# A change to a kernel

A Trainium2 kernel in raw Bass. Each change is traced through the code before it is run; then its result is given, and at the end why.

## The inputs

From the reference program:

~~~python
D_MODEL = 1024
BATCH = 1
SEQ = 256
DEPTH = 2
PL_DIM = 256
N_EVEN = (DEPTH + 1) // 2
N_ODD = DEPTH // 2
CONV_A_WIDTH = D_MODEL
CONV_A_KERNEL = 3
GDN_HEADS = 8
GDN_HEAD_DIM = 128
GDN_WIDTH = GDN_HEADS * GDN_HEAD_DIM
GDN_CONV_KERNEL = 4
GDN_CHUNK = 64
HGRN_HEAD_DIM = 128
HGRN_WIDTH = 2 * D_MODEL
HGRN_HEADS = HGRN_WIDTH // HGRN_HEAD_DIM
HGRN_CHUNK = 32
EVEN_IN = 4 * CONV_A_WIDTH + 4 * GDN_WIDTH + 2 * GDN_HEADS
EVEN_MIX = CONV_A_WIDTH + GDN_WIDTH
ODD_IN = 4 * HGRN_WIDTH
ODD_MIX = HGRN_WIDTH
DEEPNORM_ALPHA = (2.0 * DEPTH) ** 0.25
DEEPNORM_BETA = (8.0 * DEPTH) ** -0.25
NORM_EPS = 1e-5
N_MIXERS = 2
N_CONV_LAYERS = (DEPTH + 1) // 2
N_ATTN_LAYERS = DEPTH // 2
N_HEADS = 16
HEAD_DIM = D_MODEL // N_HEADS
MOBA_BLOCK = 256
MOBA_TOP_K = 3
Q_CHUNK = 64
CONV_WIDTH = 31
D_FF = 4 * D_MODEL
N_MOD = 6
EPS = 1e-6
_drawn_inputs = setup_inputs
def setup_inputs(seed=0):
    out = dict(first_inputs(seed))
    for name, value in second_inputs(seed + 1).items():
        if name != "x":
            out[name + "_2"] = value
    return out
def setup_inputs(seed=0):
    import zlib
    import numpy as np
    out = dict(_drawn_inputs(seed))
    spreads = {}
    factors = {'a_log': 2.769,
     'gdn_norm_g': 8.0,
     'lower_bounds': 8.0,
     'hgrn_norm_g': 8.0,
     'conv_b_in_2': 8.0,
     'conv_dw_b_2': 8.0,
     'conv_ln_g_2': 3.021,
     'conv_ln_b_2': 8.0,
     'conv_b_out_2': 8.0,
     'attn_q_norm_g_2': 8.0,
     'attn_k_norm_g_2': 8.0}
    for name, (base, spread) in spreads.items():
        noise = np.random.default_rng([zlib.crc32(name.encode()), seed]).standard_normal(out[name].shape)
        drawn = base * np.exp(spread * noise) if base else spread * noise
        out[name] = __import__('jax').numpy.asarray(drawn.astype(out[name].dtype))
    for name, factor in factors.items():
        out[name] = (out[name] * factor).astype(out[name].dtype)
    return out
~~~

## The kernel

This version passes the check below. Parts that the changes do not touch are left out, as marked.

~~~python
import numpy as np
import concourse.bass as bass
from concourse import mybir
from contextlib import ExitStack
T = 256
NR, NS = 3, 3
BW = 16448
ALPHA = 4.0 ** 0.25
NEG = -1.0e30
COLS = [("conv_a_w", 24), ("conv_b_w", 96), ("gdn_g", 1), ("lb", 32), ("hgrn_g", 1), ("ln_g", 16), ("ln_b", 16),
        ("ada_b", 96), ("mix_g", 16), ("mlp_g", 16), ("b_in", 16), ("dw", 248), ("dw_b", 8),
        ("cln_g", 8), ("cln_b", 8), ("b_out", 8), ("qn_g", 1), ("kn_g", 1), ("wbg", 128)]
# ... lines 13 to 25 left out
def constants():
# ... lines 27 to 35 left out
    lv = [((i // (2 * s) == j // (2 * s)) & ((i // s) % 2 == 1) & ((j // s) % 2 == 0)) for s in (1, 2, 4, 8, 16, 32, 64)]
    put("gm", np.concatenate(lv, 1).astype(np.float32))
    k = np.arange(256)[None, :]
    d0 = np.where(j >= i, -(j - i).astype(np.float32), np.float32(NEG))
    d1 = np.where(j + 128 >= k, -(j + 128 - k).astype(np.float32), np.float32(NEG))
    late = np.concatenate([i // 64 == j // 64, d0, d1], 1).astype(np.float32)
# ... lines 42 to 47 stand in the diff
class Signal:
    def __init__(self, name, sem, on=None):
        self.name, self.sem, self.on, self.n = name, sem, on, 0
    def tick(self, *point, on=None, by=1):
        self.n += by
        AT[self.name, point] = self.n
        if on or self.on:
            LATEST[on or self.on] = (self.sem, self.n)
        return self.sem
# ... lines 57 to 65 left out
    def tick(self, *point, on):
        LATEST[on] = self(*point)
        return self.sem
# ... lines 69 to 72 left out
        self.pe, self.ac, self.ve, self.gp = (Signal(name + e, new(name + e), e[1:]) for e in ("_pe", "_ac", "_ve", "_gp"))
class Names:
    pass
def schedule():
    units, slots, where, bank, ada_after = [], [], {}, {}, {}
    turn = [0, 3]
    def add(key, spec, banks=1, end=None):
        if spec is not None:
            where[key] = len(slots)
            slots.append((len(units), end or (key, 1)))
            units.append(spec)
        if banks:
            bank[key] = turn[0] % turn[1]
            turn[0] += 1
    for hp in range(4):
# ... lines 88 to 98 left out
    for i, (key, spec) in enumerate(fill):
# ... lines 100 to 103 left out
    turn[1] = 3
# ... lines 105 to 113 left out
    for hp in range(8):
# ... lines 115 to 124 left out
    def mlp(i):
        for g in range(5):
            if g < 4:
                for n in range(4 * g, 4 * g + 4):
                    add(("w1", i, n), ("mlp_w1", i, 0, 256 * n))
            if g:
# ... lines 131 to 139 stand in the diff
    return units, slots, where, bank, ada_after
def program(nc, xT, wst, wad, cols, rows, crow, pT, cst, late, out, plan):
    f32, fr, i32 = mybir.dt.float32, mybir.dt.float32r, mybir.dt.int32
    ALU, ACT, AX = mybir.AluOpType, mybir.ActivationFunctionType, mybir.AxisListType
    units, slots, where, bank_of, ada_after = schedule()
# ... lines 145 to 148 left out
    ada_unit = {u: n for n, u in ada_after.values()}
    slot_of_unit = {u: p for p, (u, _) in enumerate(slots)}
    ctx = ExitStack()
    with ctx:
# ... lines 153 to 160 left out
        XH = sb("XH", [128, 8, T], fr)
        XL = sb("XL", [128, 8, T], fr)
        YH = sb("YH", [128, 16, T], fr)
        YL = sb("YL", [128, 16, T], fr)
# ... lines 165 to 170 left out
        BIG = sb("BIG", [128, BW])
        RW = sb("RW", [8, 2, T])
        EP = sb("EP", [128, 4])
        PS = [ctx.enter_context(nc.psum_tensor(f"PS{i}", [128, 512], f32)) for i in range(8)]
        S = Names()
        S.raw = [Signal(f"raw{i}", new(f"raw{i}")) for i in range(NR)]
        S.x, S.inp, S.out = Signal("x", new("x")), Signal("inp", new("inp")), Signal("out", new("out"))
        S.p, S.late = [Signal(f"p{i}", new(f"p{i}")) for i in range(2)], Signal("late", new("late"))
        S.ad = [Signal(f"ad{i}", new(f"ad{i}")) for i in range(2)]
        S.mm = Signal("mm", new("mm"), "pe")
        S.hi, S.lo = Signal("hi", new("hi"), "ac"), Signal("lo", new("lo"), "ve")
        S.ah, S.al = Signal("ah", new("ah"), "ac"), Signal("al", new("al"), "ve")
        S.ada = Signal("ada", new("ada"), "ve")
        S.zero = Signal("zero", new("zero"), "gp")
        S.bank = [Bank(f"bank{i}", new(f"bank{i}")) for i in range(8)]
        S.gate, S.qkv, S.ca, S.l2, S.gdn, S.head, S.zb = (Stage(n, new) for n in ("gate", "qkv", "ca", "l2", "gdn", "head", "zb"))
        S.res, S.norm, S.pl, S.hg, S.mod, S.conv, S.mlp, S.att = (
            Stage(n, new) for n in ("res", "norm", "pl", "hg", "mod", "conv", "mlp", "att"))
# ... lines 189 to 194 left out
        def view(off, *shape):
            n = int(np.prod(shape))
            assert off + n <= BW, (off, shape)
            v = BIG[:, off:off + n]
            if len(shape) == 2:
                v = v.rearrange("p (a b) -> p a b", a=shape[0])
            return v
# ... lines 202 to 205 left out
        def two(b):
            return PS[b][:, :].rearrange("p (a b) -> p a b", a=2)
# ... lines 208 to 214 left out
        def own(name):
            return LATEST[name]
# ... lines 217 to 221 left out
        XHL, YHL, GHL = (XH, XL), (YH, YL), (YH[:, 8:16, :], YL[:, 8:16, :])
# ... lines 223 to 226 left out
        QKV = view(0, 24, T)
# ... lines 228 to 248 left out
        ATT = [view(4096 + 512 * i, 4, 128) for i in range(2)]
        AT2 = [view(5120 + 256 * i, 2, 128) for i in range(2)]
        HV = [view(5632 + 512 * i, 2, T) for i in range(2)]
        OH = [view(6656 + 512 * i, 2, T) for i in range(2)]
# ... lines 253 to 261 left out
        BG = SM[:, 0:8]
        DG = [view(10816 + NP * 128 * i, NP, 128) for i in range(2)]
# ... lines 264 to 273 stand in the diff
        def row(x, h):
            return cs("ident", h, 1, 8).broadcast_to([8, 128])
# ... lines 276 to 279 left out
        def half(pe, key, hl, k0, n, ready=None):
            p, b = where[key], bank_of[key]
            wh, wl = (w[p % NS][:, :].rearrange("p (k n) -> p k n", k=8) for w in (WH, WL))
            if n == 0:
                pe.wait_ge(*S.lo(p))
                vacate(pe, b, key)
            o = PS[b][:, n * T:(n + 1) * T]
            for k in range(8):
                if ready and n == 0:
                    ready(k)
                h, l = wh[:, k, n * 128:(n + 1) * 128], wl[:, k, n * 128:(n + 1) * 128]
                pe.matmul(o, h, hl[0][:, k0 + k, :], start=(k == 0), stop=False)
                pe.matmul(o, h, hl[1][:, k0 + k, :], start=False, stop=False)
                t = pe.matmul(o, l, hl[0][:, k0 + k, :], start=False, stop=(k == 7))
            t.then_inc(S.mm.tick(key, n), 1)
        def half_tok(pe, key, hl, n, ready=None):
            p, b = where[key], bank_of[key]
            wh, wl = (w[p % NS][:, :].rearrange("p (k n) -> p k n", k=8) for w in (WH, WL))
            if n == 0:
                pe.wait_ge(*S.lo(p))
                vacate(pe, b, key)
            o = PS[b][:, n * T:(n + 1) * T]
            for k in range(8):
                if ready and n == 0:
                    ready(k)
                h, l = (a[:, k, n * 128:(n + 1) * 128] for a in hl)
                pe.matmul(o, h, wh[:, k, :], start=(k == 0), stop=False)
                pe.matmul(o, h, wl[:, k, :], start=False, stop=False)
                t = pe.matmul(o, l, wh[:, k, :], start=False, stop=(k == 7))
            t.then_inc(S.mm.tick(key, n), 1)
        def product(pe, key, hl, k0, ready=None):
            half(pe, key, hl, k0, 0, ready)
            half(pe, key, hl, k0, 1)
        def ramp(pe, keys, hl, k0, ready):
# ... lines 314 to 316 left out
            for k in range(8):
                ready(k)
                for key in keys:
                    b = bank_of[key]
                    wh, wl = (w[where[key] % NS][:, :].rearrange("p (k n) -> p k n", k=8) for w in (WH, WL))
                    for n in range(2):
# ... lines 323 to 327 left out
                        if k == 7:
                            t.then_inc(S.mm.tick(key, n), 1)
        def split_hi(ac, p):
            if p < len(slots):
                u = slots[p][0]
                ac.wait_ge(*S.raw[u % NR](u))
                if p >= NS:
                    ac.wait_ge(*S.mm(*slots[p - NS][1]))
                ac.activation(WH[p % NS][:, :], RAW[u % NR][:, :], ACT.Copy).then_inc(S.hi.tick(p), 1)
# ... lines 337 to 354 left out
        def evicted(key):
            return S.bank[bank_of[key]](key)
        def frees(key):
            return S.bank[bank_of[key]]
# ... lines 359 to 367 left out
        def sync_program(sp):
# ... lines 369 to 378 left out
            for n in range(4):
                sp.wait_ge(*evicted(("w2", 1, 3, n)))
# ... lines 381 to 444 left out
        def pe_group(pe, g):
# ... lines 446 to 449 left out
            for w in range(2):
                yield
                sq = view(6144 + 4096 * g + 2048 * w, 4, T)
# ... lines 453 to 563 left out
        def pe_variance(pe, L):
            vacate(pe, 6, "var", L)
            for n in range(4):
# ... lines 567 to 569 left out
                t.then_inc(S.norm.pe.tick("sq", L, n), 1)
        def pe_pl(pe, i, ns):
            p = where["pl", i]
            wh, wl = (w[p % NS][:, :].rearrange("p (k n) -> p k n", k=2) for w in (WH, WL))
            if ns[0] == 0:
                pe.wait_ge(*S.lo(p))
                pe.wait_ge(*S.al("pt", i))
            for n in ns:
# ... lines 578 to 585 left out
                t.then_inc(S.mm.tick("pl", i, n), 1)
# ... lines 587 to 611 left out
        BL = {lv: 3 + (lv + 1) % 3 for lv in range(-1, 8)}
# ... lines 613 to 633 left out
        def pe_hg_proj(pe, hp):
            if hp == 0:
                ramp(pe, [("q", 0), ("f", 0)], XHL, 0, lambda k: pe.wait_ge(*S.al("x1", k // 2)))
# ... lines 637 to 643 left out
        def pe_out_odd(pe):
            for n in range(4):
                for m in range(2):
                    half(pe, ("oc", n), YHL, 0, m, (lambda k: pe.wait_ge(*S.al("hy", k // 2))) if n == 0 else None)
# ... lines 648 to 668 left out
        def pe_taps(pe, j):
            u, b = U[j % 2], 3 + j % 2
            pe.wait_ge(*S.conv.ac("dg", j))
            pe.wait_ge(*evicted(("glu", j)))
# ... lines 673 to 676 left out
        def pe_mlp(pe, i, L):
            for g in range(5):
                if g < 4:
                    if g == 0:
                        ramp(pe, [("w1", i, 0), ("w1", i, 1)], XHL, 0, lambda k: pe.wait_ge(*S.al(L, k)))
                    for n in range(4 * g if g else 2, 4 * g + 4):
                        product(pe, ("w1", i, n), XHL, 0)
                if g:
# ... lines 685 to 692 stand in the diff
                pe.wait_ge(*S.late("in"))
            for m in range(0, 4, 2):
                b = 3 + m // 2
                vacate(pe, b, "sum", n)
                for i in range(2):
                    t = pe.matmul(PS[b][:, i * T:(i + 1) * T], ones64, sq[:, m + i, :], start=True, stop=True)
                t.then_inc(S.att.pe.tick("sum", n, m), 1)
# ... lines 700 to 702 left out
            def scores(p):
                for hh in range(2):
                    c = 4 * n + p % 2
                    q, k = AQ[64 * hh:64 * hh + 64, c, :], AQ[64 * hh:64 * hh + 64, c + 2, :]
# ... lines 707 to 720 stand in the diff
                    hc = slice(64 * (2 * p + hh), 64 * (2 * p + hh) + 64)
                    o = PS[7][64 * hh:64 * hh + 64, :]
                    pe.matmul(o[:, 0:128], AV2[:, 0, hc], pt[:, hh, 0:128], start=True, stop=True)
# ... lines 724 to 738 stand in the diff
                    bg.remove(x)
        def tensor_program(pe):
            for n in range(12):
                product(pe, ("qkv", n % 3, n // 3), XHL, 0, (lambda k: pe.wait_ge(*S.al("x", k))) if n == 0 else None)
# ... lines 743 to 757 left out
            ramp(pe, [("glu", 0), ("glu", 1)], XHL, 0, lambda k: pe.wait_ge(*S.al("r0", k)))
            half(pe, ("glu", 2), XHL, 0, 0)
            pe_taps(pe, 0)
            half(pe, ("glu", 2), XHL, 0, 1)
            pe_taps(pe, 1)
            for j in range(3, 8):
                product(pe, ("glu", j), XHL, 0)
# ... lines 765 to 768 left out
            ramp(pe, [("co", 0), ("co", 1)], XHL, 0, lambda k: pe.wait_ge(*S.al("cln", k)))
            for n in range(2, 4):
                product(pe, ("co", n), XHL, 0)
# ... lines 772 to 788 stand in the diff
            for n in range(2, 4):
                product(pe, ("ao", n), YHL, 0)
            pe_sum(pe, "r3")
            pe_mlp(pe, 1, "r3")
        def after(ac, key):
            split_hi(ac, where[key] + NS)
# ... lines 795 to 799 left out
        def ac_qkv(ac, n):
            hp, w, i = n // 3, n % 3, n % 2
            key = ("qkv", w, hp)
            b = bank_of[key]
            ac.wait_ge(*S.mm(key, 1))
# ... lines 805 to 829 left out
        def ac_fill(ac):
            for key in FILL:
# ... lines 832 to 834 left out
                if key[0] == "a1":
                    ac.wait_ge(*S.mm(key, 1))
                    if j:
                        ac.wait_ge(*evicted(("a1", j - 1)))
                    ac.activation(HS[:, 0, :], two(b)[:, 0, :], ACT.Copy).then_inc(S.ca.ac.tick("h", j), 1)
                if key[0] == "a2":
                    ac.wait_ge(*S.ca.ve("ya", j))
                    ac.activation(ZA[:, j % 2, :], two(b)[:, 1, :], ACT.Copy).then_inc(S.bank[b].tick(key, on="ac"), 1)
                    if j % 2:
# ... lines 844 to 846 left out
                        ac.activation(YH[:, j - 1:j + 1, :], YA, ACT.Copy).then_inc(S.ah.tick("ya", j // 2), 1)
                if key[0] == "zb":
                    ac.wait_ge(*S.mm(key, 1))
                    ac.activation(ZB[j], two(b), ACT.Silu).then_inc(S.bank[b].tick(key, on="ac"), 1)
                after(ac, key)
                if key[0] == "zb" and j % 2:
                    for n in (j - 1, j):
                        ac.wait_ge(*S.zb.ve(n))
                        ac.activation(YH[:, 8 + 2 * n:10 + 2 * n, :], ZB[n], ACT.Copy).then_inc(S.ah.tick("zb", n), 1)
        def ac_group(ac, g):
# ... lines 857 to 860 left out
            for w in range(2):
                j = w * 8 + 4 * g
                base = 6144 + 4096 * g + 2048 * w
                sq, rs = view(base, 4, T), view(base + 1024, 4, T)
                ac.wait_ge(*S.qkv.ac("silu", 11))
                ac.activation(sq, QKV[:, j:j + 4, :], ACT.Square).then_inc(S.l2.ac.tick("sq", g, w), 1)
                yield
                for i in range(2):
                    ac.wait_ge(*S.l2.pe(g, w, i))
                    ac.activation(rs[:, 2 * i:2 * i + 2, :], two(GB[g][i]), ACT.Ln, bias=EPS6).then_inc(S.bank[GB[g][i]].tick("l2", g, w, on="ac"), 1)
# ... lines 871 to 875 left out
                t.then_inc(S.l2.ac.tick("rs", g, w), 1)
                yield
            for c in range(2):
# ... lines 879 to 886 left out
                if c == 0:
                    ac.wait_ge(*S.gdn.pe("kv", g))
                    ac.activation(QD, grp(b1), ACT.Copy).then_inc(S.bank[b1].tick("v", g, c, on="ac"), 1)
                for s in range(1, LEVELS):
                    yield
                    if s > 1:
                        ac.wait_ge(*S.gdn.pe("yy", g, c, s))
                        ac.activation(YY, grp(b2), ACT.Copy).then_inc(S.bank[b2].tick("yy", g, c, s, on="ac"), 1)
                    ac.wait_ge(*S.gdn.pe("m", g, c, s))
                    ac.activation(PP, grp(b0), ACT.Copy).then_inc(S.bank[b0].tick("pp", g, c, s, on="ac"), 1)
# ... lines 897 to 899 left out
                ac.activation(UU, grp(b0), ACT.Copy).then_inc(S.bank[b0].tick("uu", g, c, on="ac"), 1)
# ... lines 901 to 949 left out
        def ac_layer_end(ac, i):
# ... lines 951 to 958 left out
            ac.wait_ge(*S.mm(("ob", 3) if i == 0 else ("od", 3), 1))
# ... lines 960 to 966 left out
            def sigmoid(n):
                key = ("gate", i, n)
                ac.wait_ge(*S.mm(key, 1))
                if n >= 2:
                    ac.wait_ge(*S.res.ve("gate", i, n - 2))
                ac.activation(SG[n % 2], two(bank_of[key]), ACT.Sigmoid).then_inc(frees(key).tick(key, on="ac"), 1)
            def onward(n):
                ac.wait_ge(*S.res.ve("gate", i, n))
                if i == 0:
                    ac.activation(XH[:, 2 * n:2 * n + 2, :], X[:, 2 * n:2 * n + 2, :], ACT.Copy).then_inc(S.ah.tick("x1", n), 1)
# ... lines 977 to 993 left out
        def ac_hg_proj(ac, hp):
            i = hp % 2
            for w in ("q", "f", "v", "z"):
# ... lines 997 to 1000 left out
                ac.wait_ge(*S.mm(key, 1))
# ... lines 1002 to 1026 left out
        def ac_attend(ac, hp):
# ... lines 1028 to 1033 left out
            ac.activation(HSQ, two(6), ACT.Square).then_inc(S.bank[6].tick("o", hp, on="ac"), 1)
        def ac_hg_norm(ac, hp):
# ... lines 1036 to 1039 left out
            ac.activation(HR, two(7), ACT.Ln, scale=1.0 / 128, bias=EPS5).then_inc(S.bank[7].tick("hn", hp, on="ac"), 1)
            ac.wait_ge(*own("ac"))
            ac.activation(HR, HR, ACT.Exp, scale=-0.5).then_inc(S.hg.ac.tick("rs", hp), 1)
        def ac_hg_y(ac, hp):
            ac.wait_ge(*S.hg.ve("y", hp))
            ac.activation(YH[:, 2 * hp:2 * hp + 2, :], OH[hp % 2], ACT.Copy).then_inc(S.ah.tick("hy", hp), 1)
        def ac_level_out(ac, hp, lv):
            b, at = BL[lv], ATT[hp % 2]
# ... lines 1048 to 1055 left out
            if lv == 6:
                t = ac.activation(at[0:64, :, 64:128], half_[0:64, :, :], ACT.Copy)
            if lv == 7:
                t = ac.activation(AT2[hp % 2], grp(b)[:, 0:2, :], ACT.Copy)
            t.then_inc(S.bank[b].tick("lv", hp, lv, on="ac"), 1)
        def ac_hgrn(ac):
            for _ in ac_hg_proj(ac, 0):
                pass
            for hp in range(8):
                nxt = ac_hg_proj(ac, hp + 1) if hp < 7 else ac_out_odd(ac)
                for lv in range(-1, 8):
                    if lv >= 0:
                        ac_level_out(ac, hp, lv - 1)
                    if lv < (7 if hp < 7 else 5):
                        next(nxt)
                    if hp and lv == -1:
                        ac_attend(ac, hp - 1)
                    if hp and lv == 1:
                        ac_hg_norm(ac, hp - 1)
                    if hp and lv == 2:
                        ac_hg_y(ac, hp - 1)
                ac_level_out(ac, hp, 7)
                if hp < 7:
                    next(nxt, None)
            ac_attend(ac, 7)
            next(nxt)
# ... lines 1082 to 1085 left out
            for n in range(4):
                after(ac, ("od", n))
# ... lines 1088 to 1091 left out
        def ac_diagonals(ac, j):
            for q in range(NP):
                t = ac.activation(DG[j % 2][:, q, :], cs("ident"), ACT.Copy, scale=col("dw", 31 * j + NV + q))
            t.then_inc(S.conv.ac.tick("dg", j), 1)
        def ac_conv(ac):
            for j in range(8):
                key = ("glu", j)
                ac.wait_ge(*S.mm(key, 1))
                if j >= 2:
                    ac.wait_ge(*evicted(("glu", j - 2)))
                ac.activation(SGC[j % 2], two(bank_of[key])[:, 1, :], ACT.Sigmoid, bias=col("b_in", 8 + j)).then_inc(S.conv.ac.tick("sg", j), 1)
# ... lines 1103 to 1109 left out
            for k in range(8):
# ... lines 1111 to 1113 left out
                ac.activation(XH[:, k, :], CO[:, k, :], ACT.Copy).then_inc(S.ah.tick("cln", k), 1)
        def ac_gated(ac, key, n, L):
            if L:
                if n == 3:
                    ac.preload_act_table_set(OPEN)
                ac.wait_ge(*evicted(key))
                ac_square(ac, L, n, X)
        def ac_mlp(ac, i, Lnext):
            for g in range(5):
                if g < 4:
                    for n in range(4 * g, 4 * g + 4):
                        key, o, r = ("w1", i, n), 8 * (g % 2) + 2 * (n % 4), RL[n % 2]
                        after(ac, key)
                        ac.wait_ge(*S.mm(key, 1))
                        if n >= 2:
                            ac.wait_ge(*S.al("h", i, n - 2))
                        ac.activation(r, two(bank_of[key]), ACT.Relu).then_inc(frees(key).tick(key, on="ac"), 1)
                        if g >= 2 and n % 4 == 0:
                            ac.wait_ge(*S.mm(("w2", i, g - 2, 3), 1))
                        ac.wait_ge(*S.mlp.ve("r2", i, n))
                        ac.activation(YH[:, o:o + 2, :], r, ACT.Copy).then_inc(S.ah.tick("h", i, n), 1)
                if g:
                    for n in range(4):
                        key = ("w2", i, g - 1, n)
                        if g < 4 or n < 3:
# ... lines 1139 to 1157 stand in the diff
                ac.activation(rs[:, m:m + 2, :], two(b), ACT.Ln, scale=1.0 / 64, bias=EPS6).then_inc(S.bank[b].tick("sum", n, on="ac"), 1)
            yield
            ac.wait_ge(*S.bank[4]("sum", n))
            ac.activation(rs, rs, ACT.Exp, scale=-0.5).then_inc(S.att.ac.tick("rs", n), 1)
            yield
            yield
            def rest(p):
                sc = SCB[p % 2]
                mx, rsum = (MXS[p % 2][:, a:a + 4].rearrange("p (h q) -> p h q", h=2) for a in (0, 4))
                ac.wait_ge(*S.att.ve("mx", p))
                for hh in range(2):
                    ac.activation(sc[:, hh, 0:128], sc[:, hh, 0:128], ACT.Exp, bias=mx[:, hh, 0:1], scale=0.125, accum_out=rsum[:, hh, 0:1])
# ... lines 1170 to 1192 stand in the diff
                ac.activation(XH[:, k, :], X[:, k, :], ACT.Copy).then_inc(S.ah.tick("x", k), 1)
            for p in range(NS):
# ... lines 1195 to 1216 left out
            after(ac, ("gate", 1, 3))
            ac_conv(ac)
            after(ac, ("co", 0))
            ac_gated(ac, ("co", 0), 0, "r1")
            ac_gated(ac, ("co", 1), 1, "r1")
            after(ac, ("co", 1))
            ac_gated(ac, ("co", 2), 2, "r1")
            after(ac, ("co", 2))
            ac_gated(ac, ("co", 3), 3, "r1")
            ac_rms_mod(ac, "r1", mod(0, 3))
            after(ac, ("co", 3))
# ... lines 1228 to 1244 stand in the diff
            ac_gated(ac, ("ao", 0), 0, "r3")
            ac_gated(ac, ("ao", 1), 1, "r3")
            after(ac, ("ao", 1))
            ac_gated(ac, ("ao", 2), 2, "r3")
            after(ac, ("ao", 2))
            ac_gated(ac, ("ao", 3), 3, "r3")
            ac_rms_mod(ac, "r3", mod(1, 3))
            after(ac, ("ao", 3))
            ac_mlp(ac, 1, None)
        def then(ve, key):
            split_lo(ve, where[key] + NS)
# ... lines 1256 to 1290 left out
        def ve_qkv(ve, n):
            hp, w, i = n // 3, n % 3, n % 2
            key = ("qkv", w, hp)
            ve.wait_ge(*evicted(key))
# ... lines 1295 to 1303 left out
        def ve_fill(ve):
            owed = ("qkv", 2, 3)
            for key in FILL:
# ... lines 1307 to 1310 left out
                owed = key
                yield
                if key[0] == "a1":
# ... lines 1314 to 1318 left out
                    ve.tensor_tensor(CH[:, 0, 4:260], two(b)[:, 1, :], HS[:, 0, :], ALU.mult).then_inc(S.bank[b].tick(key, on="ve"), 1)
# ... lines 1320 to 1326 left out
                if key[0] == "a2":
                    ve.wait_ge(*S.mm(key, 1))
# ... lines 1329 to 1331 left out
                    ve.tensor_tensor(YA[:, j % 2, :], two(b)[:, 0, :], AA[:, 0, :], ALU.mult).then_inc(S.ca.ve.tick("ya", j), 1)
# ... lines 1333 to 1343 left out
        def ve_residual(ve, key, first):
            n = key[1]
            x = X[:, 2 * n:2 * n + 2, :]
            ve.wait_ge(*S.mm(key, 1))
# ... lines 1348 to 1351 left out
            t.then_inc(frees(key).tick(key, on="ve"), 1)
        def ve_sum_pairs(ve, L, n, src, prev):
            ve.wait_ge(*own("ve"))
            if n == 1:
                ve.tensor_tensor(ACC, prev, src, ALU.add).then_inc(S.norm.ve.tick("acc", L, n), 1)
            if n > 1:
                ve.tensor_tensor(ACC, ACC, src, ALU.add).then_inc(S.norm.ve.tick("acc", L, n), 1)
# ... lines 1359 to 1363 left out
        def ve_group(ve, g):
# ... lines 1365 to 1368 left out
            for w in range(2):
                j = w * 8 + 4 * g
                src, rs = QKV[:, j:j + 4, :], view(6144 + 4096 * g + 2048 * w + 1024, 4, T)
# ... lines 1372 to 1449 left out
        def ve_scaled(ve, L, gain, src, lo):
            ve.wait_ge(*S.norm.ac("rstd", L))
            ve.wait_ge(*own("ve"))
            for k in range(9):
                if k < 8:
                    stt(ve, XC[:, k, :], src[:, k, :], gain(k), NRS, ALU.mult, ALU.mult).then_inc(S.norm.ve.tick("v", L, k), 1)
# ... lines 1456 to 1462 left out
        def ve_layer_end(ve, i):
            L = f"ln{i}"
            ve.wait_ge(*S.ah("pt", i))
            ve.tensor_tensor(YL[:, 0:2, :], PTB, YH[:, 0:2, :].bitcast(f32), ALU.subtract).then_inc(S.al.tick("pt", i), 1)
# ... lines 1467 to 1471 left out
            for n in range(4):
                key, sg, x = ("gate", i, n), SG[n % 2], X[:, 2 * n:2 * n + 2, :]
                ve.wait_ge(*evicted(key))
# ... lines 1475 to 1489 left out
        def ve_hg_proj(ve, hp):
# ... lines 1491 to 1498 left out
            ve.wait_ge(*evicted(("f", hp)))
# ... lines 1500 to 1545 left out
        def ve_level_out(ve, hp, lv):
            if lv >= 5:
                return
            b, at = BL[lv], ATT[hp % 2]
            if lv < 0:
                ve.wait_ge(*S.hg.gp("at", hp))
                t = ve.copy_predicated(at, bm(cs("ident").bitcast(i32), 4), grp(b))
            else:
# ... lines 1554 to 1558 left out
                to = at.rearrange("p m (b i s) -> p m b i s", i=2, s=w)[:, :, :, 1, :]
# ... lines 1560 to 1562 left out
        def ve_hg_y(ve, hp):
            o = OH[hp % 2]
            ve.wait_ge(*S.hg.ac("rs", hp))
            stt(ve, o, o, col("hgrn_g"), HR, ALU.mult, ALU.mult).then_inc(S.hg.ve.tick("n", hp), 1)
            ve.wait_ge(*own("ve"))
            ve.wait_ge(*evicted(("z", hp)))
            ve.tensor_tensor(o, o, HZ[hp % 2], ALU.mult).then_inc(S.hg.ve.tick("y", hp), 1)
            ve.wait_ge(*S.ah("hy", hp))
            ve.wait_ge(*own("ve"))
            ve.tensor_tensor(YL[:, 2 * hp:2 * hp + 2, :], o, YH[:, 2 * hp:2 * hp + 2, :].bitcast(f32), ALU.subtract).then_inc(S.al.tick("hy", hp), 1)
        def ve_hgrn(ve):
            n = STREAM_ADA
            for _ in ve_hg_proj(ve, 0):
                pass
            for hp in range(8):
                nxt = ve_hg_proj(ve, hp + 1) if hp < 7 else ve_out_odd(ve)
                for lv in range(-1, 8):
                    ve_level(ve, hp, lv)
                    if lv >= 0:
                        ve_level_out(ve, hp, lv - 1)
                    if lv < (7 if hp < 7 else 5):
                        next(nxt)
                        if lv in ((3, 5) if hp < 7 else (1, 3)):
                            side_ada(ve, n)
                            n += 1
                    if hp and lv == 2:
                        ve_hg_y(ve, hp - 1)
                if hp < 7:
                    next(nxt, None)
            next(nxt)
            ve_mods(ve, 0)
            ve_hg_y(ve, 7)
            next(nxt)
            next(nxt, None)
            for m in range(4):
                ve_residual(ve, ("od", m), False)
                ve_mean_pairs(ve, "ln1", m, X)
                if m == 1:
                    then(ve, ("od", 0))
                    then(ve, ("od", 1))
                if m == 2:
                    then(ve, ("od", 2))
        def ve_mods(ve, i):
# ... lines 1606 to 1612 left out
            if i == 0:
                ve.wait_ge(*own("ve"))
                ve.tensor_tensor(BG, col("b_out", 0, 8), mod(0, 2), ALU.mult).then_inc(S.mod.ve.tick("bg"), 1)
# ... lines 1616 to 1622 left out
        def ve_conv(ve):
            for j in range(8):
# ... lines 1625 to 1631 left out
                stt(ve, u[:, 30:286], two(bank_of[key])[:, 0, :], col("b_in", j), SGC[j % 2], ALU.add, ALU.mult).then_inc(frees(key).tick(key, on="ve"), 1)
# ... lines 1633 to 1640 left out
                ve.tensor_tensor(CO[:, j, :], CO[:, j, :], c2, ALU.add).then_inc(S.conv.ve.tick(j, "sum"), 1)
# ... lines 1642 to 1650 left out
        def ve_gated(ve, key, i, q, n, L):
            ve.wait_ge(*S.mm(key, 1))
# ... lines 1653 to 1655 left out
            t.then_inc(frees(key).tick(key, on="ve"), 1)
            if L:
                ve_square_pairs(ve, L, n)
        def ve_mlp(ve, i, Lnext):
            a = SIDE_ADA
            for g in range(5):
                if i == 0 and g == 4:
                    ve_mods(ve, 1)
                if g < 4:
                    for n in range(4 * g, 4 * g + 4):
                        key, o, r = ("w1", i, n), 8 * (g % 2) + 2 * (n % 4), RL[n % 2]
                        ve.wait_ge(*evicted(key))
# ... lines 1668 to 1674 left out
                        then(ve, key)
                if g:
                    for n in range(4):
                        key = ("w2", i, g - 1, n)
                        ve_gated(ve, key, i, 5, n, Lnext if g == 4 else None)
                        if i == 0 and n % 2 and a < 48:
                            side_ada(ve, a)
# ... lines 1682 to 1689 stand in the diff
            ve.wait_ge(*S.att.ac("rs", n))
            for m, nm in ((0, "qn_g"), (2, "kn_g")):
                t = stt(ve, src[:, m:m + 2, :], src[:, m:m + 2, :], col(nm), rs[:, m:m + 2, :], ALU.mult, ALU.mult)
            t.then_inc(S.att.ve.tick("n", n), 1)
            yield
            def scores(p):
                sc, mx = SCB[p % 2], MXS[p % 2][:, 0:4].rearrange("p (h q) -> p h q", h=2)
                if p == 0:
                    ve.wait_ge(*S.late("in"))
                if p >= 2:
                    ve.wait_ge(*S.att.pe("tr", p - 2, 1))
                for hh in range(2):
                    slope = float(2.0 ** (-0.5 * (2 * p + hh + 1)))
                    ve.wait_ge(*S.att.pe("s", p, hh))
                    stt(ve, sc[:, hh, :], dist, slope * 8.0, PS[3 + hh][:, 0:384], ALU.mult, ALU.add).then_inc(S.bank[3 + hh].tick("s", p, on="ve"), 1)
                ve.wait_ge(*own("ve"))
                ve.tensor_reduce(mx[:, :, 0], sc[:, :, 0:128], AX.X, ALU.max)
                ve.tensor_reduce(mx[:, :, 1], sc[:, :, 128:384], AX.X, ALU.max).then_inc(S.att.ve.tick("m", p), 1)
                ve.wait_ge(*own("ve"))
                ve.tensor_scalar(MXS[p % 2][:, 0:4], MXS[p % 2][:, 0:4], -0.125, None, ALU.mult).then_inc(S.att.ve.tick("mx", p), 1)
            def rest(p):
                sc, rsum = SCB[p % 2], MXS[p % 2][:, 4:8].rearrange("p (h q) -> p h q", h=2)
                ve.wait_ge(*S.att.ac("ex", p))
                ve.reciprocal(MXS[p % 2][:, 4:8], MXS[p % 2][:, 4:8]).then_inc(S.att.ve.tick("rc", p), 1)
# ... lines 1714 to 1732 stand in the diff
                ve.tensor_tensor(XL[:, k, :], X[:, k, :], XH[:, k, :].bitcast(f32), ALU.subtract).then_inc(S.al.tick("x", k), 1)
            for p in range(NS):
                split_lo(ve, p)
            for n in range(12):
# ... lines 1737 to 1741 left out
                if n < 11:
                    then(ve, ("qkv", n % 3, n // 3))
# ... lines 1744 to 1748 left out
            for n in range(4):
# ... lines 1750 to 1754 left out
                if n == 2:
                    then(ve, ("ob", 2))
# ... lines 1757 to 1760 left out
            then(ve, ("gate", 1, 3))
            ve_conv(ve)
            for n in range(4):
                ve_gated(ve, ("co", n), 0, 2, n, "r1")
                if n == 1:
                    then(ve, ("co", 0))
                    then(ve, ("co", 1))
            then(ve, ("co", 2))
            ve_rms_mod(ve, "r1", mod(0, 4), mod(0, 3))
            then(ve, ("co", 3))
# ... lines 1771 to 1786 stand in the diff
            for n in range(4):
                ve_gated(ve, ("ao", n), 1, 2, n, "r3")
                if n == 1:
                    then(ve, ("ao", 0))
                    then(ve, ("ao", 1))
            then(ve, ("ao", 2))
            ve_rms_mod(ve, "r3", mod(1, 4), mod(1, 3))
            then(ve, ("ao", 3))
# ... lines 1795 to 1874 left out
~~~

## The check

Each version is built for the chip and then run in the instruction-level simulator with its race detector on. The run must end, and the outputs must be finite and agree with the reference within bounds. A version can fail by a data race, a semaphore race, a deadlock, NaN or inf, wrong values, a read of memory that it has not written, or a refusal by the build. The simulator fills memory that was never written with NaN and refuses most reads of bytes that still belong to an earlier tile. The race detector takes semaphore waits and drains, with what follows from them, as order. Queue order serves between TensorE's matmuls and transposes, except in the row-tile case below; on another engine it does not order a compute instruction's write after an earlier compute instruction's read, whatever the distance. It also counts as data races, when nothing orders them, two engines on one PSUM bank and 32-partition quadrant, reads included; two matmuls from different row tiles of one tiling mode into one bank and quadrant; and two Pool instructions in which different Q7 cores both read or both write the same 16 partitions, the cores being counted from each operand's start partition. A wait on an engine's compute instruction covers its earlier compute instructions. Most reads of SBUF or PSUM bytes last written under another tensor's name are refused, padding included.

## Change 1, to the kernel above

~~~diff
--- before.py
+++ after.py
@@ -42,6 +42,7 @@
     return f, late
 LEVELS = 7
 STREAM_ADA = 18
+QK = [(w, n) for n in range(4) for w in range(2)]
 SIDE_ADA = 34
 AT = {}
 LATEST = {}
@@ -131,9 +132,8 @@
                 for n in range(4):
                     add(("w2", i, g - 1, n), ("mlp_w2", i, 8 * (g - 1), 256 * n))
     mlp(0)
-    for n in range(4):
-        for w in range(3):
-            add(("at", w, n), ("attn_w_qkv", 0, 0, 1024 * w + 256 * n))
+    for w, n in QK + [(2, n) for n in range(4)]:
+        add(("at", w, n), ("attn_w_qkv", 0, 0, 1024 * w + 256 * n))
     for n in range(4):
         add(("ao", n), ("attn_w_o", 0, 0, 256 * n))
     mlp(1)
@@ -264,10 +264,10 @@
         RL = [view(7168 + 512 * j, 2, T) for j in range(2)]
         AQ = view(4096, 16, T)
         AV2 = view(8192, 2, 1024)
-        NB = [(view(10240 + 2048 * i, 4, T), view(11264 + 2048 * i, 4, T)) for i in range(2)]
+        NSQ, NRT = view(10240, 4, T), view(11264, 4, T)
         ones64, dist = LATE[:, 0:128], LATE[:, 128:512]
         SCB = [view(768 * i, 2, 384) for i in range(2)]
-        PTA = [view(1536 + 768 * i, 2, 384) for i in range(2)]
+        PTA = [view((1536, 2304, 3072, 12288, 13056, 13824)[i], 2, 384) for i in range(6)]
         MXS = [SM[:, 200 + 8 * i:208 + 8 * i] for i in range(2)]
         def mod(i, q):
             return MOD[:, 48 * i + 8 * q:48 * i + 8 * q + 8]
@@ -685,8 +685,8 @@
                     for n in range(4):
                         product(pe, ("w2", i, g - 1, n), YHL, 8 * ((g - 1) % 2),
                                 (lambda k: pe.wait_ge(*S.al("h", i, 4 * (g - 1) + k // 2))) if n == 0 else None)
-        def pe_att(pe, n):
-            sq = NB[n % 2][0]
+        def pe_att(pe, n, done):
+            sq = NSQ
             yield
             pe.wait_ge(*S.att.ac("sq", n))
             if n == 0:
@@ -707,14 +707,29 @@
                     vacate(pe, 3 + hh, "s", p)
                     pe.matmul(PS[3 + hh][:, 0:128], q[:, 0:128], k[:, 0:128], start=True, stop=True)
                     pe.matmul(PS[3 + hh][:, 128:384], q[:, 128:256], k, start=True, stop=True).then_inc(S.att.pe.tick("s", p, hh), 1)
-            def values(p):
-                sc, pt = SCB[p % 2], PTA[p % 2]
+            def turn(p):
+                sc = SCB[p % 2]
                 pe.wait_ge(*S.att.ve("sc", p))
                 for hh in range(2):
                     vacate(pe, 5 + hh, "pt", p)
                     for q in range(3):
                         t = tr(pe, PS[5 + hh][:, blk(q)], sc[:, hh, blk(q)])
                     t.then_inc(S.att.pe.tick("tr", p, hh), 1)
+                done.add(p)
+            pe.wait_ge(*S.att.ve("n", n))
+            scores(2 * n)
+            yield
+            yield
+            scores(2 * n + 1)
+            turn(2 * n)
+            yield
+            yield
+            turn(2 * n + 1)
+        def pe_values(pe, n, done):
+            for p in (2 * n, 2 * n + 1):
+                while p not in done:
+                    yield
+                pt = PTA[p % 6]
                 pe.wait_ge(*S.bank[6]("pt", p))
                 vacate(pe, 7, "y", p)
                 for hh in range(2):
@@ -724,15 +739,7 @@
                     pe.matmul(o[:, 128:256], AV2[:, 0, hc], pt[:, hh, 128:256], start=True, stop=False)
                     t = pe.matmul(o[:, 128:256], AV2[:, 1, hc], pt[:, hh, 256:384], start=False, stop=True)
                 t.then_inc(S.att.pe.tick("pv", p), 1)
-            pe.wait_ge(*S.att.ve("n", n))
-            scores(2 * n)
-            yield
-            yield
-            scores(2 * n + 1)
-            values(2 * n)
-            yield
-            yield
-            values(2 * n + 1)
+                yield
         def run_steps(bg):
             for x in list(bg):
                 if next(x, "end") == "end":
@@ -772,17 +779,20 @@
             pe_sum(pe, "r1")
             pe_mlp(pe, 0, "r1")
             pe_sum(pe, "r2")
-            bg = []
+            bg, done = [], set()
             ramp(pe, [("at", 0, 0), ("at", 1, 0)], XHL, 0, lambda k: pe.wait_ge(*S.al("r2", k)))
+            bg.append(pe_att(pe, 0, done))
+            for w, n in QK[2:]:
+                for m in range(2):
+                    half(pe, ("at", w, n), XHL, 0, m)
+                    run_steps(bg)
+                if w:
+                    bg.append(pe_att(pe, n, done))
             for n in range(4):
-                for w in range(0 if n else 2, 3):
-                    for m in range(2):
-                        if w == 2:
-                            half_tok(pe, ("at", w, n), XHL, m)
-                        else:
-                            half(pe, ("at", w, n), XHL, 0, m)
-                        run_steps(bg)
-                bg.append(pe_att(pe, n))
+                for m in range(2):
+                    half_tok(pe, ("at", 2, n), XHL, m)
+                    run_steps(bg)
+                bg.append(pe_values(pe, n, done))
             while bg:
                 run_steps(bg)
             ramp(pe, [("ao", 0), ("ao", 1)], YHL, 0, lambda k: pe.wait_ge(*S.bank[7]("y", k)))
@@ -1139,19 +1149,19 @@
                             after(ac, key)
                         if g == 4:
                             ac_gated(ac, key, n, Lnext)
-        def ac_att(ac, n):
-            sq, rs = NB[n % 2]
+        def ac_att(ac, n, done):
+            sq, rs = NSQ, NRT
             src = AQ[:, 4 * n:4 * n + 4, :]
             ac.wait_ge(*evicted(("at", 1, n)))
             if n == 0:
                 ac.wait_ge(*S.ada(47))
-            if n >= 2:
-                ac.wait_ge(*S.att.pe("sum", n - 2, 2))
+            if n:
+                ac.wait_ge(*S.att.pe("sum", n - 1, 2))
             ac.activation(sq, src, ACT.Square).then_inc(S.att.ac.tick("sq", n), 1)
             yield
             ac.preload_act_table_set(OPEN)
-            if n >= 2:
-                ac.wait_ge(*S.att.ve("n", n - 2))
+            if n:
+                ac.wait_ge(*S.att.ve("n", n - 1))
             for m in range(0, 4, 2):
                 b = 3 + m // 2
                 ac.wait_ge(*S.att.pe("sum", n, m))
@@ -1170,23 +1180,28 @@
                     t = ac.activation(sc[:, hh, 128:384], sc[:, hh, 128:384], ACT.Exp, bias=mx[:, hh, 1:2], scale=0.125,
                                       accum_out=rsum[:, hh, 1:2])
                 t.then_inc(S.att.ac.tick("ex", p), 1)
-            def values(p):
-                pt = PTA[p % 2]
+            def turn(p):
                 for hh in range(2):
                     ac.wait_ge(*S.att.pe("tr", p, hh))
-                    if p >= 2 and hh == 0:
-                        ac.wait_ge(*S.att.pe("pv", p - 2))
-                    ac.activation(pt[:, hh, :], PS[5 + hh][:, 0:384], ACT.Copy).then_inc(S.bank[5 + hh].tick("pt", p, on="ac"), 1)
+                    if p >= 6 and hh == 0:
+                        ac.wait_ge(*S.att.pe("pv", p - 6))
+                    ac.activation(PTA[p % 6][:, hh, :], PS[5 + hh][:, 0:384], ACT.Copy).then_inc(S.bank[5 + hh].tick("pt", p, on="ac"), 1)
+                done.add(p)
+            yield
+            rest(2 * n)
+            yield
+            turn(2 * n)
+            yield
+            rest(2 * n + 1)
+            yield
+            turn(2 * n + 1)
+        def ac_values(ac, n, done):
+            for p in (2 * n, 2 * n + 1):
+                while p not in done:
+                    yield
                 ac.wait_ge(*S.att.pe("pv", p))
                 ac.activation(YH[:, p, :], PS[7][:, 0:T], ACT.Copy).then_inc(S.ah.tick("at", p), 1)
-            yield
-            rest(2 * n)
-            yield
-            values(2 * n)
-            yield
-            rest(2 * n + 1)
-            yield
-            values(2 * n + 1)
+                yield
         def scalar_program(ac):
             ac.wait_ge(*S.x("all"))
             for k in range(8):
@@ -1228,17 +1243,17 @@
             ac_mlp(ac, 0, "r2")
             ac_rms_mod(ac, "r2", mod(1, 0))
             after(ac, ("w2", 0, 3, 3))
-            bg = []
-            for n in range(4):
-                for w in range(3):
-                    key = ("at", w, n)
-                    run_steps(bg)
-                    run_steps(bg)
-                    after(ac, key)
-                    ac.wait_ge(*S.mm(key, 1))
-                    o = AV2[:, :, 256 * n:256 * n + 256] if w == 2 else AQ[:, 4 * n + 2 * w:4 * n + 2 * w + 2, :]
-                    ac.activation(o, two(bank_of[key]), ACT.Copy).then_inc(frees(key).tick(key, on="ac"), 1)
-                bg.append(ac_att(ac, n))
+            bg, done = [], set()
+            for w, n in QK + [(2, n) for n in range(4)]:
+                key = ("at", w, n)
+                run_steps(bg)
+                run_steps(bg)
+                after(ac, key)
+                ac.wait_ge(*S.mm(key, 1))
+                o = AV2[:, :, 256 * n:256 * n + 256] if w == 2 else AQ[:, 4 * n + 2 * w:4 * n + 2 * w + 2, :]
+                ac.activation(o, two(bank_of[key]), ACT.Copy).then_inc(frees(key).tick(key, on="ac"), 1)
+                if w:
+                    bg.append((ac_att if w == 1 else ac_values)(ac, n, done))
             while bg:
                 run_steps(bg)
             after(ac, ("ao", 0))
@@ -1682,8 +1697,8 @@
                             a += 1
                         if i or g < 4 or n < 3:
                             then(ve, key)
-        def ve_att(ve, n):
-            rs, src = NB[n % 2][1], AQ[:, 4 * n:4 * n + 4, :]
+        def ve_att(ve, n, done):
+            rs, src = NRT, AQ[:, 4 * n:4 * n + 4, :]
             yield
             yield
             yield
@@ -1714,19 +1729,23 @@
                 ve.wait_ge(*own("ve"))
                 ve.tensor_tensor(sc[:, :, 0:128], sc[:, :, 0:128], bc(rsum[:, :, 0], 128), ALU.mult)
                 ve.tensor_tensor(sc[:, :, 128:384], sc[:, :, 128:384], bc(rsum[:, :, 1], 256), ALU.mult).then_inc(S.att.ve.tick("sc", p), 1)
-            def values(p):
+            scores(2 * n)
+            yield
+            rest(2 * n)
+            yield
+            scores(2 * n + 1)
+            done.add(2 * n)
+            yield
+            rest(2 * n + 1)
+            yield
+            done.add(2 * n + 1)
+        def ve_values(ve, n, done):
+            for p in (2 * n, 2 * n + 1):
+                while p not in done:
+                    yield
                 ve.wait_ge(*S.ah("at", p))
                 ve.tensor_tensor(YL[:, p, :], PS[7][:, 0:T], YH[:, p, :].bitcast(f32), ALU.subtract).then_inc(S.bank[7].tick("y", p, on="ve"), 1)
-            scores(2 * n)
-            yield
-            rest(2 * n)
-            yield
-            scores(2 * n + 1)
-            values(2 * n)
-            yield
-            rest(2 * n + 1)
-            yield
-            values(2 * n + 1)
+                yield
         def vector_program(ve):
             for k in range(8):
                 ve.wait_ge(*S.ah("x", k))
@@ -1771,16 +1790,15 @@
             ve_mlp(ve, 0, "r2")
             ve_rms_mod(ve, "r2", mod(1, 1), mod(1, 0))
             then(ve, ("w2", 0, 3, 3))
-            bg = []
-            owed = None
-            for n in range(4):
-                for w in range(3):
-                    run_steps(bg)
-                    if owed:
-                        then(ve, owed)
-                    owed = ("at", w, n)
-                    run_steps(bg)
-                bg.append(ve_att(ve, n))
+            bg, done, owed = [], set(), None
+            for w, n in QK + [(2, n) for n in range(4)]:
+                run_steps(bg)
+                if owed:
+                    then(ve, owed)
+                owed = ("at", w, n)
+                run_steps(bg)
+                if w:
+                    bg.append((ve_att if w == 1 else ve_values)(ve, n, done))
             then(ve, owed)
             while bg:
                 run_steps(bg)
~~~

### Trace

1. Hunks in order.
 - QK: a new list giving (0,0),(1,0),(0,1),(1,1),(0,2),(1,2),(0,3),(1,3).
 - schedule: slots and banks for "at" follow QK, then the four w=2 units.
 - Buffers: NB becomes the single NSQ (10240) and NRT (11264). PTA grows to six.
 - pe_att is split into scores/turn and pe_values, linked by `done`.
 - tensor_program: q and k for all n first, then half_tok, appending pe_values after each.
 - ac_att/ac_values: sq and rs guards go from n-2 to n-1, and the pv guard from p-2 to p-6.
 - scalar_program: new order, with ac_values appended after each w=2 eviction.
 - ve_att/ve_values and vector_program: the same split.

2. Space. NSQ is 10240..11264 and NRT 11264..12288. The upper PTA views are 12288..13056, 13056..13824 and 13824..14592, below BW 16448. The lower ones are 1536..3840, below AQ at 4096. SCB is 0..1536 and AV2 is 8192..10240. No printed attention buffer overlaps another. Earlier owners of 3072..3840 and 14336..14592 are partly left out.

3. Does one NSQ/NRT pair suffice? sq(n) waits `S.att.pe("sum", n - 1, 2)`, the last read of the old sq. The Ln waits `S.att.ve("n", n - 1)`, the last read of the old rs. Both are closed by those lines.

4. Step clock. Let T count run_steps calls after key index 1, (1,0). Each later key makes two, so index 8, (2,0), owns T13 and T14, and index 9 owns T15 and T16. Instance att n takes step k at T = 4n + k on every engine. Three lines between the sums and `def scores` on PE are left out. If they are three yields, PE step 2 is sums, 5 scores(2n), 7 scores(2n+1) and turn(2n), and 9 turn(2n+1). VE scores at 5, rests at 6, scores at 7, rests at 8. ScalarE does sq at 1, Ln at 2, Exp at 3, rest at 6, turn at 7, rest at 8, turn at 9. The three engines match.

5. Deadlock? First trips: PE T5 issues s0. T6 issues sum1 after VE T5 evicts s0. ScalarE T6 rests 0, then takes the Ln of sum1. PE T7 issues s1 after that Ln, then turn 0 after VE T6. Middle: PE T13 issues turn 3 and s4. T14 issues sum3 after VE T13. ScalarE T14 does rest(4), then the Ln of sum3. Last: turn 7 is at T21 and values(7) at T22, after done gains 7. pt 6 on ScalarE at T19 waits pv 0, issued by PE at T15. No wait points forward, so no cycle is seen.

6. `done` is one set per engine, so each engine decides by its own order. PE adds 0 at T7, and v0 is appended after T14, so values(0) comes at T15, values(1) at T16, values(2) at T17. ScalarE and VE consume in the same p order. Bank 7 therefore alternates PE, ScalarE read, VE read, guarded by pv, ah("at") and the y eviction.

7. Is PTA reuse safe? Slot p % 6 is rewritten at p=6 and 7 behind `S.att.pe("pv", p - 6)`. That closes it.

8. Who orders AV2 before values? AV2[:, :, 0:256] is written on ScalarE by `ac.activation(o, two(bank_of[key]), ACT.Copy)` for key (2,0). values(0) reads `AV2[:, 0, hc]` with hc 0:64 and 64:128. The only waits in pe_values are `pe.wait_ge(*S.bank[6]("pt", p))` and `vacate(pe, 7, "y", p)`. Previously, pt for head pair 2n was issued by ScalarE after it had evicted (2,n), because ac_att(n) was appended after that eviction. One wait on pt then covered AV2 through in-order completion.

9. In the new order pt 0 is ScalarE step T7, during index 4, and pt 1 is T9. The eviction of (2,0) follows T14. The pt wait now covers nothing about AV2.

10. Could another PE wait before values(0) cover it? List those up to T15.
 - half_tok (2,1) vacates its bank, three products back: (0,3), index 6, evicted on ScalarE before (2,0).
 - Its `S.lo(p)` is slot index 9, split by VE at `then` of index 6. The hi half comes from ScalarE `after` of index 6, also earlier.
 - sum3 (T14) waits sq 3, ScalarE T13.
 - s5 vacates banks 3 and 4, last held by sum3, evicted by the Ln of ScalarE T14, just before the (2,0) copy.
 - turn(4) waits VE sc 4, which needs ex 4, ScalarE T14, again before the copy. Its vacate of banks 5 and 6 needs pt 3, ScalarE T13.
 - Bank 7 at p=0 was last held by earlier work.
 PE's own completion of mm(2,0) only lets the ScalarE copy start. Nothing makes PE wait for it. The Trainium skill's architecture overview has the engines as parallel processors ordered only by semaphores, and calls unsynchronised access to one memory a real hazard.

11. Do later pairs share this? values(1) vacates y 0, which follows ScalarE's read for p=0, issued after the (2,0) copy, so p=1 is covered. values(2) at T17 needs columns 256:384, copied by (2,1) after ScalarE T16. Its waits reach ex 5 (T16), the rs of n=3 (T15) and at 1 (T16), all before that copy. The same gap returns at p=2.

12. How much rests on the left-out lines? With two yields instead of three, turn(4) only moves earlier and the wait for n 3 lands at T16, after values(0), so the gap stays. Only a single yield would put the wait for n 3 (rs 3, ScalarE T15) ahead of values(0). Three lines, and the match of step numbers in step 4, speak against that. The body of vacate is unseen too, but it takes bank 7, not AV2.

13. Would uninitialised memory be reported instead? The bytes at 8192.. belong to BIG and were written by earlier layers under the same name, such as the `view(6144 + ...)` buffers of the gdn part. The read would return stale or new data, so an ordering fault is the natural report.

14. Weighing. Space, NSQ/NRT reuse, PTA reuse, bank 7 and the queue cycles close. The fault expected first is the unordered pair of ScalarE's write of AV2 by key (2,0) and PE's matmul read in values(0). It exists on every schedule, whatever the timing. The forecast is a data race on SBUF.

Verdict before the run: it fails with a data race (chance of passing: 7 in 100).

### Result

The version failed with a data race.

~~~text
RaceCondition: Single-core race (core 0)
READ(BIG) without proper synchronization with prior op WRITE(BIG) which is Activation instruction #772, but this READ is only synchronized with Activation instructions through #770.
Prior Instruction I-2195 : ACT Activation wait:S[s_mm]>=290 out=[dt.float32@BIG_set+8192:[[16448, 128], [1024, 2], [1, 256]]] in=[dt.float32@PS1_set:[[512, 128], [1, 512]], 0, 1, 0] func=ActivationFunctionType.Copy  update:S[s_bank1]++1
Current Instruction I-14046 :  PE Matmult wait:S[s_bank7]>=31 out=[dt.float32@PS7_set:[[512, 64], [1, 128]]] in=[dt.float32@BIG_set+1536:[[16448, 128], [1, 128]], dt.float32@BIG_set+8192:[[16448, 128], [1, 64]]] start_tensor_calc=True stop_tensor_calc=True tile_size=(128, 64) tile_position=(0, 0) 
~~~

## Trying a fix

Steps 8 to 11 found this: Activation #772 (I-2195, from PS1, update s_bank1) is the key (2,0) copy into AV2 at 8192; I-14046 is values(0), covered through #770 only. `pe_values` must wait for its `("at", 2, n)` eviction; one wait there serves both pairs.

~~~diff
--- before.py
+++ after.py
@@ -727,4 +727,5 @@
             turn(2 * n + 1)
         def pe_values(pe, n, done):
+            pe.wait_ge(*evicted(("at", 2, n)))
             for p in (2 * n, 2 * n + 1):
                 while p not in done:
~~~

The wait counts the AV2 copy itself, for every n, so pairs 0 and 2 no longer depend on other waits. ScalarE reaches each copy using only PE work issued before `values(2 * n)`, so no cycle appears. The bank's next eviction follows a product that vacates it, hence no semaphore race. Earlier owners of the upper PTA space in left-out lines remain the main risk. Chance of passing: 87 in 100.

The patched version passed the check.

The pass confirms the added wait and shows no hidden fault in the upper PTA space that the forecast named. The patched version was not run on a chip. It cures the fault: the wait counts the copy that `pe_values` reads, adds no order beyond that need, and keeps the whole reordering. Waiting before `bg.append(pe_values(pe, n, done))` would also serve, but would hold PE before the other steps in `bg`.

## Why change 1 failed

The deciding rule is the check's: a wait on an engine's compute instruction covers its earlier compute instructions, and not later ones. Before the change AV2's copy stood ahead of the pt instructions in ScalarE's order, so the pt wait covered both.

A chip could give wrong values too: the Trainium skill's architecture overview calls unsynchronised access by two engines a real hazard, and PE could read old BIG bytes if ScalarE lagged.

The trace in hindsight. The forecast was right, by the real cause. Steps 8 to 10 decided it.

One step is false in a number. Step 9 says pt 0 is "step T7, during index 4"; by step 4's own clock index 4 owns T5 and T6, so T7 belongs to index 5, `(1, 2)`. The argument is unchanged.

Step 4 guessed three yields in left-out lines and step 12 bounded that guess; the failure speaks against the single-yield case, and #770 is likely the Ln of step 10. The gap at p = 2 in step 11 is not named by the message. By the same clock it likely returns at p = 4 and p = 6, which step 11 leaves out; the patched version's wait covers every n.

To carry over. When work is split off and the producers on a queue are reordered, list every operand the consumer reads and check that the waits on its queue up to that read still reach each writer. Where a wait covers a second buffer only through issue order, that cover is lost when the buffer's writer moves behind the instruction that the wait counts, unless another wait reaches it.
